# A change to a kernel

A Trainium2 kernel in raw Bass. Each change is traced through the code before it is run; then its result is given, and at the end why.

## The inputs

From the reference program:

~~~python
D_MODEL = 2048
BATCH = 1
SEQ = 256
DEPTH = 2
PLE_DIM = 256
N_EVEN = (DEPTH + 1) // 2
N_ODD = DEPTH // 2
CHUNK = 64
CONV_W = 4
EPS = 1e-6
A_DK = 128
A_WIDTH = D_MODEL // 2
A_HEADS = A_WIDTH // A_DK
A_DV = A_WIDTH // A_HEADS
A_QK = A_HEADS * A_DK
B_WIDTH = D_MODEL // 2
B_BLOCK = 128
B_BLOCKS = B_WIDTH // B_BLOCK
LRU_C = 8.0
C_DK = 128
C_DV = 256
C_WIDTH = D_MODEL
C_HEADS = C_WIDTH // C_DV
C_QK = C_HEADS * C_DK
EVEN_IN = 2 * A_QK + 2 * A_WIDTH + 2 * B_WIDTH
EVEN_MIX = A_WIDTH + B_WIDTH
ODD_IN = 2 * C_QK + 3 * C_WIDTH + 2 * C_HEADS
ODD_MIX = C_WIDTH
N_EVEN_2 = (DEPTH + 1) // 2
N_ODD_2 = DEPTH // 2
N_MEM = 256
ROPE_THETA = 500000.0
ROT_FRAC = 4
Q_BLOCK = 128
MLA_HEADS = 8
MLA_Q_RANK = 512
MLA_KV_RANK = 256
MLA_NOPE = 128
MLA_ROPE = 64
MLA_V = 128
MOBA_HEADS = 8
MOBA_DH = 128
MOBA_BLOCK = 256
MOBA_TOPK = 3
MOBA_QCHUNK = 32
SWA_HEADS = 16
SWA_KV_HEADS = 2
SWA_DH = 64
SWA_WINDOW = 128
DIL_HEADS = 6
DIL_DH = 128
MEM_HEADS = 4
MEM_DH = 128
def setup_inputs(seed=0):
    out = dict(first_inputs(seed))
    for name, value in second_inputs(seed + 1).items():
        if name != "x":
            out[name + "_2"] = value
    return out
def setup_inputs(seed=0):
    import zlib
    import numpy as np
    out = dict(_drawn_inputs(seed))
    spreads = {}
    factors = {'e_norm': 4.604,
     'a_lb_logits': 8.0,
     'a_norm': 7.356,
     'b_conv_b': 3.951,
     'b_b_r': 8.0,
     'b_b_i': 8.0,
     'o_norm': 5.548,
     'c_conv_b': 8.0,
     'c_b_i': 8.0,
     'c_norm': 8.0,
     'ple_norm': 4.487,
     'ev_norm_g_2': 8.0,
     'ev_q_norm_g_2': 8.0,
     'ev_kv_norm_g_2': 8.0,
     'ev_mem_norm_g_2': 8.0,
     'od_norm_g_2': 8.0,
     'od_sinks_2': 48.776,
     'od_mem_norm_g_2': 8.0,
     'final_norm_g_2': 7.852}
    for name, (base, spread) in spreads.items():
        noise = np.random.default_rng([zlib.crc32(name.encode()), seed]).standard_normal(out[name].shape)
        drawn = base * np.exp(spread * noise) if base else spread * noise
        out[name] = __import__('jax').numpy.asarray(drawn.astype(out[name].dtype))
    for name, factor in factors.items():
        out[name] = (out[name] * factor).astype(out[name].dtype)
    return out
~~~

## The kernel

This version passes the check below. Parts that the changes do not touch are left out, as marked.

~~~python
import numpy as np
T = 256
P = 128
D = 2048
KD = D // P
EPS = 1e-6
SLOTS = 4
RAW_SLOTS = 8
CELLS_MAX = 4
PACKED = P // 2
NEG = -1.0e30
def stage_table():
# ... lines 13 to 52 left out
def unit_cells(blocks, nb):
    n = 2 if blocks < 16 else 8 if blocks == 16 else 10
    small, more = divmod(blocks, n)
# ... lines 56 to 77 left out
        self.name, self.x, self.blocks, self.pairs, self.nb = row[:5]
# ... lines 79 to 131 left out
def build(nc, A, out):
# ... lines 133 to 138 left out
    ADD, SUB, MUL, MAX = ALU.add, ALU.subtract, ALU.mult, ALU.max
# ... lines 140 to 142 left out
    with ctx:
        def sb(name, shape, dt=F32):
            return ctx.enter_context(nc.sbuf_tensor(name, shape, dt))
        def sem(name):
            return ctx.enter_context(nc.semaphore(name))
        with nc.sbuf_tensor("oa", [P, 32, T], F32) as oa:
            pass
        xa = sb("xa", [P, 16, 2 * T], F32R)
        with nc.sbuf_tensor("ob", [P, 40, T], F32) as ob:
            pass
        xb = sb("xb", [P, 20, 2 * T], F32R)
        with nc.sbuf_tensor("os", [P, 12, T], F32) as os:
# ... lines 155 to 162 left out
        tb = sb("tb", [P, 2, T])
# ... lines 164 to 172 left out
        small = sb("small", [P, 64])
# ... lines 174 to 181 left out
        ps = ctx.enter_context(nc.psum_tensor("ps", [P, 8, 512], F32))
# ... lines 183 to 187 left out
        def spare(bank):
            return ps[:, bank, :].rearrange("p (a b) -> p a b", b=T)
        sq_next, sq_second = spare(4), spare(5)
        def level_sums(g):
            return ob[:, 8:14, :].rearrange("p a b -> p (a b)") if g == 0 else (
# ... lines 193 to 199 left out
        def wide(ap, n):
            return ap.unsqueeze(2).to_broadcast([P, n, T])
        def along(ap, n):
            return ap.unsqueeze(1).to_broadcast([P, n, T])
        x_loaded = [sem(f"x_loaded{i}") for i in range(8)]
        gain_loaded, ident_loaded = sem("gain_loaded"), sem("ident_loaded")
        cols_loaded, consts_loaded = sem("cols_loaded"), sem("consts_loaded")
        unit_loaded = [sem(f"unit_loaded{i}") for i in range(RAW_SLOTS)]
        act_rounded, unit_used = sem("act_rounded"), sem("unit_used")
        lo_pool, lo_dve = sem("lo_pool"), sem("lo_dve")
        pair_out = sem("pair_out")
        x_ready = sem("x_ready")
        sq_ready, sq_added, sums_ready = sem("sq_ready"), sem("sq_added"), sem("sums_ready")
        sq_folded = sem("sq_folded")
        var_ready, std_ready = sem("var_ready"), sem("std_ready")
        rs_ready, turned_ready, rst_ready = sem("rs_ready"), sem("turned_ready"), sem("rst_ready")
        dve_step, act_step = sem("dve_step"), sem("act_step")
        ones_set = sem("ones_set")
        stream_loaded = [sem("stream_loaded0"), sem("stream_loaded1")]
# ... lines 219 to 227 stand in the diff
        lr_conv, lr_w, lr_pre, lr_act, lr_x = (
            sem("lr_conv"), sem("lr_w"), sem("lr_pre"), sem("lr_act"), sem("lr_x"))
        lr_th, lr_a, lr_sq, lr_fix, lr_root, lr_u = (
            sem("lr_th"), sem("lr_a"), sem("lr_sq"), sem("lr_fix"), sem("lr_root"), sem("lr_u"))
        y_gate, y_done = sem("y_gate"), sem("y_done")
        g_sig = sem("g_sig")
        gained, new_h, hi_ready, gate_sum, gate_sig, h_gained = (
            sem("gained"), sem("new_h"), sem("hi_ready"), sem("gate_sum"), sem("gate_sig"), sem("h_gained"))
        cv_pre, cv_sig, cv_done = sem("cv_pre"), sem("cv_sig"), sem("cv_done")
        mg_split = sem("mg_split")
        mg_in, mg_exp, mg_lf, mg_g, mg_gcols, mg_max = (
            sem("mg_in"), sem("mg_exp"), sem("mg_lf"), sem("mg_g"), sem("mg_gcols"), sem("mg_max"))
        ml_s, ml_mask, ml_e, ml_p, ml_o, ml_h, ml_sums, ml_var, ml_std = (
            sem("ml_s"), sem("ml_mask"), sem("ml_e"), sem("ml_p"), sem("ml_o"), sem("ml_h"),
            sem("ml_sums"), sem("ml_var"), sem("ml_std"))
        ml_sq, ml_sq_sum, ml_den = sem("ml_sq"), sem("ml_sq_sum"), sem("ml_den")
        rope_loaded, kpe_ready = sem("rope_loaded"), sem("kpe_ready")
        at_s, at_neg, at_e, at_p, at_turned, at_pt, at_o, at_done = (
            sem("at_s"), sem("at_neg"), sem("at_e"), sem("at_p"), sem("at_turned"), sem("at_pt"), sem("at_o"),
            sem("at_done"))
# ... lines 248 to 254 left out
        for name, squares, additions in (("x", 8, 7), ("ple0", 8, 7), ("h1", 8, 7), ("mem", 8, 7), ("ple1", 8, 7),
                                         ("first", 16, 14), ("cq", 2, 1), ("ckv", 1, 0), ("x3", 8, 7), ("last", 8, 6)):
# ... lines 257 to 261 left out
        ZX_AT, ZX_END, n = {}, {}, 0
        for slot in range(18):
# ... lines 264 to 278 left out
        class Steps:
            def __init__(self, eng, s):
                self.eng, self.s, self.n = eng, s, 0
            def post(self, ins):
                self.n = self.n + 1
                ins.then_inc(self.s, 1)
            def wait(self):
                self.eng.wait_ge(self.s, self.n)
            def __call__(self, ins):
                self.post(ins)
                self.wait()
# ... lines 290 to 331 left out
        def wait_lo(eng, st, p, q, back=0):
# ... lines 333 to 338 left out
            last = st.pairs - 1
# ... lines 340 to 343 left out
            eng.wait_ge(lo_dve if mine else lo_pool, (p + before) * each + (count - last * each))
        block = ctx.enter_context(nc.Block())
        @block.sync
        def _(sp):
            def load(st):
                wd = A["w_" + st.name]
                def pair(p, par, units=None):
                    for q in units or range(st.upp):
                        at = sum(st.sizes[:q])
                        slot, _, n, unit, _ = unit_of(st, p, par, q)
# ... lines 354 to 358 left out
                        sp.dma_start(raw[:, slot, 0:n], src[:, at:at + n]).then_inc(unit_loaded[slot], 16)
# ... lines 360 to 391 left out
        def _(pool):
            def split(st):
                def pair(p, par, units=None):
                    for q in units or range(st.upp):
                        if (not isinstance(p, int) or p >= st.lo_from) and q in st.lo_dve:
                            continue
                        at, slot, n, unit, _ = unit_of(st, p, par, q)
# ... lines 399 to 420 left out
                def sigmoid_zb(c):
                    zb = ob[:, 32 + 2 * c:34 + 2 * c, :]
                    pool.wait_ge(z_sig, 2 + c // 2)
                    nc.gpsimd.tensor_tensor(zb, zb, ob[:, 28 + 2 * c:30 + 2 * c, :] if c < 2 else
                                            ob[:, 12 + 2 * c:14 + 2 * c, :], MUL).then_inc(z_pool, 1)
# ... lines 426 to 438 left out
        def _(pe):
            mm = nc.tensor.matmul
            def product(st, p, par, new=None, units=None):
# ... lines 442 to 457 left out
                for q in units:
                    cells, slot = st.cells(p, q), unit_of(st, p, par, q)[1]
# ... lines 460 to 508 left out
            def sums(name):
                acc, half = square_sums(name)
# ... lines 511 to 513 left out
                mm(ps[:, 7, half * T:half * T + T], ones[:, :], acc[:, 0, :], start=True, stop=True).then_inc(sums_ready, 1)
# ... lines 515 to 530 left out
            def lru_gates(n):
# ... lines 532 to 538 left out
                for j in range(2):
                    wt = (gs, pt)[j][:, :, :, :].rearrange("p a b c -> p (a b c)")
                    ins = mm(ps[:, 4 + n % 4, j * T:(j + 1) * T], wt[:, n * P:(n + 1) * P], ob[:, n, :],
# ... lines 542 to 555 left out
            def head_sums(c):
                pe.wait_ge(hn_gate, c + 1)
                if c >= 2:
                    pe.wait_ge(hn_mix, c + 1)
                for j in range(2):
                    ins = mm(ps[:, HN_BANK[c], j * T:(j + 1) * T], ones[:, :], w[:, 8 + 2 * c + j, :],
                             start=True, stop=True)
                ins.then_inc(hn_sums, 1)
            for g in range(2):
                for level in range(9):
                    n = 9 * g + level
# ... lines 567 to 577 stand in the diff
                        if level < 8:
                            for tt in range(2):
                                c, size, half = hd * T + tt * P, 2 ** level, P // 2
                                bank, at = 4 + c // 512, c % 512
                                if level == 0:
                                    ins = mm(ps[:, bank, at:at + P], k_[:, hd, tt * P:(tt + 1) * P],
                                             q_[:, hd, tt * P:(tt + 1) * P], start=True, stop=True)
                                elif level == 7:
                                    ins = mm(ps[0:half, bank, at + half:at + P], k_[:, hd, tt * P:tt * P + half],
                                             q_[:, hd, tt * P + half:(tt + 1) * P], start=True, stop=True)
                                else:
                                    for side in range(2):
                                        here = slice(side * half, (side + 1) * half)
                                        to = ps[here, bank, at + side * half:at + (side + 1) * half]
                                        queries = q_[:, hd, tt * P + side * half:tt * P + (side + 1) * half]
                                        to, queries = (ap.rearrange("p (n s) -> p n s", s=size)[:, :, size // 2:size]
                                                       for ap in (to, queries))
                                        ins = mm(to, k_[:, hd, tt * P + side * half:tt * P + (side + 1) * half], queries,
                                                 start=True, stop=True)
                                        if (hd, tt, side) == (3, 1, 0):
                                            ins.then_inc(hg_lv_out, 1)
                        else:
                            ins = mm(ps[:, 4, hd * P:(hd + 1) * P], k_[:, hd, 0:P], q_[:, hd, P:T],
                                     start=True, stop=True)
                    ins.then_inc(hg_lv_out, 1 if 1 <= level <= 6 else 2)
                    if n == 17:
                        head_sums(0)
                    for k, (p, q) in enumerate(ZX_AT[n]):
                        product(zx, p, p % 2, units=(q,))
                        if n == 17 and k == 0:
                            pe.wait_ge(hg_masked, 18)
                            head_sums(1)
                pe.wait_ge(hg_masked, 9 * g + 9)
# ... lines 611 to 662 left out
            def ml_scores(hd):
# ... lines 664 to 668 left out
                mm(ps[:, 5, :], rows_of[:, hd:hd + 1].to_broadcast([P, P]), gm_parts, start=True, stop=True).then_inc(ml_s, 1)
# ... lines 670 to 738 left out
            def attend(couples, gate, a, values_ready, memory_ready=None):
                def chunk(c):
                    p, first, last = gate_chunk(couples, c)
# ... lines 742 to 744 left out
                for c, heads in enumerate(couples):
# ... lines 746 to 748 left out
                    else:
                        p, _, last = gate_chunk(couples, c)
# ... lines 751 to 784 left out
            for b in range(2):
                pe.wait_ge(sq_ready, NORMS["last"][2] + b)
# ... lines 787 to 789 left out
        def _(act):
# ... lines 791 to 800 left out
            def rounded(st, p, q, par=None):
                at, slot, n, unit, loads = unit_of(st, p, par, q)
# ... lines 803 to 805 left out
                if st.packed:
                    af(packed_halves(slot)[0], raw[:, at, 0:n].rearrange("p (c n) -> p c n", n=PACKED),
                       ACT.Copy).then_inc(act_rounded, 1)
                    return
                af(w_hi[:, slot, 0:n], raw[:, at, 0:n], ACT.Copy).then_inc(act_rounded, 1)
# ... lines 811 to 849 left out
            def round_h(name, update, j, par, gain):
# ... lines 851 to 858 left out
                if gain is None:
                    af(x[:, ds(j * 2, 2), 0:T], hp, ACT.Copy).then_inc(hi_ready, 1)
                else:
                    for b in range(2):
                        ins = af(x[:, ds(j * 2 + b, 1), 0:T], hp[:, b:b + 1, :], ACT.Copy,
                                 scale=cols[:, ds(j * 2 + (COL_AT[gain] + b), 1)])
# ... lines 865 to 867 left out
            def gain_stream(name, j, par, src, gain):
                if not (isinstance(j, int) and j < 2):
                    act.wait_ge(x_ready, j + (XR[name] - 1))
                for b in range(2):
                    ins = af(spare(5 - par)[:, b, :], src[:, b, :], ACT.Copy,
                             scale=cols[:, ds(j * 2 + (COL_AT[gain] + b), 1)])
# ... lines 874 to 885 left out
            def x_norm(k):
                j = k - 7
                if 0 <= j < 8:
                    if j > 2:
                        act.wait_ge(sq_added, j - 2)
                    af(spare(6 + j % 2) if j else sq_sum, h[:, 2 * j:2 * j + 2, :], ACT.Square).then_inc(sq_ready, 1)
# ... lines 892 to 899 left out
            def lru_sigmoids(n):
# ... lines 901 to 904 left out
                af(ob[:, 8 + n, :], pre[:, 0:T], ACT.Sigmoid, bias=col("b_b_r", 1, n)).then_inc(lr_act, 1)
                af(pre[:, T:2 * T], pre[:, T:2 * T], ACT.Sigmoid, bias=col("b_b_i", 1, n)).then_inc(lr_act, 1)
            def ein_behind(p, par, q):
                if (p, q) == (2, 2):
                    root("x", RS_LAYER)
                if (p, q) == (3, 1):
                    act.wait_ge(par_in, 1)
                    af(small[:, 0:24], small[:, 0:24], ACT.Exp).then_inc(par_exp, 1)
# ... lines 913 to 915 left out
                if p == 9:
                    r = ob[:, 8 + q, :]
# ... lines 918 to 921 left out
                    af(ps[:, 4 + q // 2, q % 2 * T:(q % 2 + 1) * T], r, ACT.Tanh,
                       scale=small[:, 40 + q:41 + q]).then_inc(lr_th, 1)
                    act.wait_ge(lr_th, q + 1)
                    af(r, r, ACT.Exp, scale=small[:, 48 + q:49 + q]).then_inc(lr_a, 1)
                if p == 10:
                    c = q % 4
                    if q < 4:
                        act.wait_ge(lr_a, 2 * c + 2)
                        af(ob[:, 24 + 2 * c:26 + 2 * c, :], ob[:, 8 + 2 * c:10 + 2 * c, :], ACT.Square).then_inc(lr_sq, 1)
                    else:
                        act.wait_ge(lr_fix, c + 1)
                        af(ps[:, 4 + c, :], ps[:, 4 + c, :], ACT.Sqrt).then_inc(lr_root, 1)
                if p == 11 and q < 4:
                    act.wait_ge(lr_u, q + 1)
                    act.wait_ge(pair_out, STORED["ein"] + 8)
# ... lines 937 to 946 stand in the diff
                    act.wait_ge(pair_out, STORED["ein"] + 9 + c)
# ... lines 948 to 963 stand in the diff
                act.wait_ge(hg_o, g + 1)
                for k in range(2):
                    af(w[:, 8 + 4 * g + 2 * k:10 + 4 * g + 2 * k, :], spare(6 + k), ACT.Square).then_inc(hn_gate, 1)
            def y_high(src, c, k):
                af(xb[:, 2 * k:2 * k + 2, 0:T], src, ACT.Copy).then_inc(y_hi, 1)
            def head_roots(c):
                r = w[:, 8 + 2 * c:10 + 2 * c, :]
                act.wait_ge(hn_sums, c + 1)
                step(af(r, spare(HN_BANK[c]), ACT.Abs_reciprocal_sqrt, bias=small[:, 56:57], scale=1.0 / P))
                af(roots_squared(c), r, ACT.Square).then_inc(hn_std, 1)
            def keep_ple0(p):
                st = ST["ple0"]
                act.wait_ge(unit_used, st.unit0 + (p + 1) * st.upp)
                act.wait_ge(pair_out, st.pair0 + p)
                af(ob[:, 2 * p + 24:2 * p + 26, :], one_bank(st, p), ACT.Copy).then_inc(pair_out, 1)
            def ple_unit(p):
                rounded(ple0, p, 0)
            for slot in range(18):
# ... lines 982 to 989 stand in the diff
                        act.wait_ge(z_dve, 1)
                        af(ob[:, 16:20, :], ob[:, 36:40, :], ACT.Sigmoid).then_inc(z_sig, 1)
                        y_high(w[:, 32:34, :], 0, 0)
# ... lines 993 to 999 stand in the diff
                        y_high(w[:, 34:36, :], 1, 1)
                if slot == 4:
                    act.wait_ge(pair_out, STORED["einz"] + 2)
                    af(ob[:, 16:20, :], w[:, 24:28, :], ACT.Sigmoid).then_inc(z_sig, 1)
                if slot == 10:
                    act.wait_ge(pair_out, STORED["einz"] + 4)
                    af(ob[:, 28:32, :], ob[:, 32:36, :], ACT.Sigmoid).then_inc(z_sig, 1)
            act.wait_ge(pair_out, STORED["einz"] + 7)
            act.wait_ge(z_pool, 3)
            af(ob[:, 28:30, :], w[:, 28:30, :], ACT.Sigmoid).then_inc(z_sig, 1)
# ... lines 1010 to 1017 left out
            af(ob[:, 30:32, :], w[:, 30:32, :], ACT.Sigmoid).then_inc(z_sig, 1)
# ... lines 1019 to 1023 left out
            y_high(spare(HN_BANK[0]), 0, 4)
# ... lines 1025 to 1050 left out
            def keep_ple(p):
# ... lines 1052 to 1055 left out
                af(pl_of(1, p), one_bank(st, p), ACT.Copy).then_inc(pair_out, 1)
# ... lines 1057 to 1095 left out
            def gate_sigmoid(sg, p, par):
                act.wait_ge(gate_sum, p + (GS[sg.name] + 1))
                a = ps[:, banks(sg, par), 0:T]
                af(a, a, ACT.Sigmoid).then_inc(gate_sig, 1)
# ... lines 1100 to 1112 left out
            def conv_sigmoid(p, par):
# ... lines 1114 to 1116 left out
                af(sm[:, par, :, :], spare(4 + par), ACT.Sigmoid).then_inc(cv_sig, 1)
            def mg_behind(p, par, q):
                if p == 0 and q == 4:
                    conv_sigmoid(7, 1)
                if p == 0 and q == 10:
                    act.wait_ge(mg_in, 1)
                    af(w[:, 36, :], w[:, 36, :], ACT.Exp, scale=-1.0).then_inc(mg_exp, 1)
# ... lines 1124 to 1135 left out
                if p == 1 and q == 13:
                    act.wait_ge(mg_g, 2)
                    af(small[:, 0:16], ps[:, 7, 0:16], ACT.Copy).then_inc(mg_gcols, 1)
# ... lines 1139 to 1147 left out
            def head_gates(hd):
# ... lines 1149 to 1152 left out
                af(w[:, 36:38, :], oa[:, 4 * hd:4 * hd + 2, :], ACT.Sigmoid).then_inc(y_gate, 1)
# ... lines 1154 to 1156 left out
            for hd in range(8):
                gates_chunk(3 * hd)
                act.wait_ge(ml_mask, hd + 1)
                for kt in range(2):
                    af(sm[:, 0, kt, kt * P:T], sm[:, 0, kt, kt * P:T], ACT.Exp, scale=-1.0,
                       bias=small[:, 8 * kt + hd:8 * kt + hd + 1]).then_inc(ml_e, 1)
# ... lines 1163 to 1254 left out
            def attend(couples, gate, a, then):
                st = ST[gate]
                def chunk(c, start, end):
                    p, first, last = gate_chunk(couples, c)
# ... lines 1259 to 1268 left out
                for c, heads in enumerate(couples):
                    p, _, last = gate_chunk(couples, c)
# ... lines 1271 to 1324 left out
            def gain_last(j):
                act.wait_ge(sq_ready, j + (NORMS["last"][0] + 1))
                for b in range(2):
                    ins = af(h[:, ds(j * 2 + b, 1), :], h[:, ds(j * 2 + b, 1), :], ACT.Copy,
                             scale=cols[:, ds(j * 2 + (COL_AT["final_norm_2"] + b), 1)])
# ... lines 1330 to 1355 left out
        def _(dve):
            step = Steps(dve, dve_step)
            tt, ts, stt, cp = (nc.vector.tensor_tensor, nc.vector.tensor_scalar, nc.vector.scalar_tensor_tensor,
# ... lines 1359 to 1367 left out
            def lower(st, p, par):
# ... lines 1369 to 1371 left out
                for q in st.lo_dve:
                    at, slot, n, unit, _ = unit_of(st, p, par, q)
# ... lines 1374 to 1387 left out
            def take(st, p, par, dst, scale):
                tt(dst, sums_of(st, p, par), along(rs[:, scale, :], st.nb), MUL).then_inc(pair_out, 1)
# ... lines 1390 to 1403 left out
            def root(name, which, width):
                half = square_sums(name)[1]
                dve.wait_ge(sums_ready, ROOTS[name] + (2 if name in ("first", "cq") else 1))
                ts(ps[:, 6, 0:T], ps[:, 7, half * T:half * T + T], 1.0 / width, EPS, MUL, ADD).then_inc(var_ready, 1)
# ... lines 1408 to 1421 left out
            def lower_x(src, x, kt, count, gain=None):
                hi, lo = (x[:, ds(kt, 2), half * T:(half + 1) * T] for half in range(2))
                if gain is None:
                    tt(lo, src, hi.bitcast(F32), SUB).then_inc(x_ready, 1)
# ... lines 1426 to 1470 left out
            for j in range(1, 8):
                dve.wait_ge(sq_ready, j + 1)
                tt(sq_sum, sq_sum, spare(6 + j % 2), ADD).then_inc(sq_added, 1)
# ... lines 1474 to 1477 left out
            tt(w[:, 32:34, :], a, tb[:, :, :], ADD).then_inc(pair_out, 1)
# ... lines 1479 to 1484 left out
            def bounds_in():
# ... lines 1486 to 1489 left out
                ts(small[:, 16:24], small[:, 40:48], -1.0, None, MUL).then_inc(par_in, 1)
            def bounds_out():
# ... lines 1492 to 1500 left out
                ts(small[:, 48:56], small[:, 40:48], -1.0, None, MUL).then_inc(par_done, 1)
                step(tt(col("ev_norm"), col("ev_norm"), col("final_norm"), MUL))
            def convolve_block(n):
                xb_, xc = w[:, 32 + n, :], ob[:, n, :]
# ... lines 1505 to 1511 left out
                step.post(stt(xc[:, 3:T], xb_[:, 0:T - 3], tap(0), acc[:, 3:T], MUL, ADD))
                cp(xc[:, 0:3], acc[:, 0:3]).then_inc(lr_conv, 1)
            def turned_scale(n, at, count=2):
                dve.wait_ge(turned_ready, n)
                cp(rst[:, at:at + count], ps[:, 7, T:T + count]).then_inc(rst_ready, 1)
                dve.wait_ge(rst_ready, n)
            def values(name, p, scale, *runs):
# ... lines 1519 to 1521 left out
                for t in range(2):
                    at = 0
                    for k, (block, n) in enumerate(runs):
                        ins = ts(w[:, block:block + n, t * P:(t + 1) * P],
                                 ps[:, 2 * par + t, at * P:(at + n) * P].rearrange("p (a b) -> p a b", b=P),
                                 rst[:, scale + t:scale + t + 1], None, MUL)
                        at += n
                        if t == 0 or k < len(runs) - 1:
                            step.post(ins)
# ... lines 1531 to 1541 stand in the diff
                    take(ST["ein"], p, p % 2, w[:, at:at + 2, :], RS_LAYER)
                    dve.wait_ge(pair_out, STORED["ein"] + p + 1)
                if p == 1:
                    dve.wait_ge(pair_out, STORED["ein"] + 1)
                    step(tt(w[:, 32:34, :], w[:, 32:34, :], along(rs[:, RS_LAYER, :], 2), MUL))
                if p == 1:
                    bounds_in()
                if p == 2:
# ... lines 1550 to 1558 left out
                if p in (5, 7):
                    for n in range(2 * p - 10, 2 * p - 6):
                        dve.wait_ge(lr_act, 2 * n + 2)
                        tt(ig[:, n, :], ps[:, 4 + n % 4, T:2 * T], ob[:, n, :], MUL).then_inc(lr_x, 1)
                if p == 8:
                    dve.wait_ge(consts_loaded, 16 * 4)
                    step(cp(lvl[:, :, :].rearrange("p a b -> p (a b)"), ob[:, 36:40, :].rearrange("p a b -> p (a b)")))
                    dve.wait_ge(lr_x, 8)
                if p == 9:
                    for c in range(4):
                        dve.wait_ge(lr_th, 2 * c + 2)
                        dve.wait_ge(lr_sq, c + 1)
                        stt(spare(4 + c), ob[:, 24 + 2 * c:26 + 2 * c, :], 1.0, spare(4 + c), ADD, MUL).then_inc(lr_fix, 1)
                    for c in range(4):
                        dve.wait_ge(lr_root, c + 1)
                        u = ig[:, 2 * c:2 * c + 2, :]
                        tt(u, u, spare(4 + c), MUL).then_inc(lr_u, 1)
                if p == 10:
                    dve.wait_ge(lr_u, 4)
                    for c in range(4):
                        dve.wait_ge(hg_sig, c + 1)
                        qc = q[:, 2 * c:2 * c + 2, :]
                        tt(qc, qc, spare(4 + c), MUL).then_inc(hg_q, 1)
                    for n in range(4):
                        recur(n)
            for n in range(4, 6):
                recur(n)
            for c in range(4):
                dve.wait_ge(hg_sig, 5 + c)
# ... lines 1588 to 1638 stand in the diff
                if level < 8:
                    size = max(2 ** level, 1)
                    later = slice(size // 2, size)
                    nc.vector.copy_predicated(
                        am[:, 0:1024].rearrange("p (c n s) -> p c n s", c=8, s=size)[:, :, :, later],
                        lvl[:, level, :].rearrange("p (n s) -> p n s", s=size)[:, :, later].unsqueeze(1).to_broadcast(
                            [P, 8, P // size, size - size // 2]),
                        ps[:, 4:6, :].rearrange("p a b -> p (a b)").rearrange(
                            "p (c n s) -> p c n s", c=8, s=size)[:, :, :, later],
                    ).then_inc(hg_masked, 1)
                else:
                    cp(am[:, 1024:1536], ps[:, 4, :]).then_inc(hg_masked, 1)
                dve.wait_ge(hg_masked, n + 1)
            def gated_by(c):
                y = w[:, 32 + 2 * c:34 + 2 * c, :]
                dve.wait_ge(z_pool, 3 + c)
                tt(y, y, ob[:, 32 + 2 * c:34 + 2 * c, :], MUL).then_inc(z_dve, 1)
                dve.wait_ge(z_dve, c + 1)
            def results(slot):
                p = ZX_END.get(slot - 1)
                if p is not None:
                    buf, at = (w, 24) if p < 2 else (ob, 28) if p < 6 else (w, 16)
                    store("einz", buf, at, RS_LAYER, p, p + 1)
            def mixed(g, k):
                dve.wait_ge(hn_gate, 2 * g + k + 1)
                for j in range(2):
                    hd = 4 * g + 2 * k + j
                    ins = stt(w[:, hd, :], spare(6 + k)[:, j, :], col("a_norm", 1, hd), w[:, 24 + hd, :], MUL, MUL)
                    if j == 0:
                        step.post(ins)
                ins.then_inc(hn_mix, 1)
            def head_out(c):
                v, r, yc = spare(HN_BANK[c]), w[:, 8 + 2 * c:10 + 2 * c, :], w[:, 2 * c:2 * c + 2, :]
# ... lines 1672 to 1674 left out
                dve.wait_ge(hn_mix, c + 1)
                stt(v, v, -0.5 / P, yc, MUL, MUL).then_inc(hn_y, 1)
                dve.wait_ge(hn_y, c + 1)
            def y_low(src, k):
                dve.wait_ge(y_hi, k + 1)
                lower_x(src, xb, 2 * k, XR["y0"] + k + 1)
            def keep_ple(p):
                st = ST["ple0"]
                dve.wait_ge(unit_used, st.unit0 + (p + 1) * st.upp)
                cp(w[:, 2 * p + 16:2 * p + 18, :], one_bank(st, p)).then_inc(pair_out, 1)
            step(nc.vector.memset(small[:, 56:57], EPS))
# ... lines 1686 to 1714 stand in the diff
                    if g and level in (4, 6):
                        gated_by(level // 2 - 2)
                    masked(g, level)
                    if g and level == 5:
                        y_low(w[:, 32:34, :], 0)
                    if g and level == 8:
                        y_low(w[:, 34:36, :], 1)
                    if level != 7:
# ... lines 1723 to 1730 left out
            step(tt(z, z, ob[:, 30:32, :], MUL))
# ... lines 1732 to 1738 left out
            y_low(spare(HN_BANK[0]), 4)
            head_out(2)
            y_low(spare(HN_BANK[1]), 5)
# ... lines 1742 to 1744 left out
            def tail(l, x_h, x_next, gain_next, x_next_buf):
# ... lines 1746 to 1762 left out
                def gate_pair(p, par, pl=w, pl_at=16):
# ... lines 1764 to 1766 left out
                    tt(a, a, tb[:, :, :], ADD).then_inc(gate_sum, 1)
# ... lines 1768 to 1772 left out
                    step.wait()
# ... lines 1774 to 1788 left out
                late = (lambda p, par: gate_pair(p, par, ob, 24)) if l == 0 else gate_pair
# ... lines 1790 to 1804 left out
            def silu(p, par):
                dve.wait_ge(cv_sig, p + 1)
                tt(w[:, ds(p * 2, 2), :], spare(4 + par), sm[:, par, :, :], MUL).then_inc(cv_done, 1)
# ... lines 1808 to 1841 left out
            for p in range(4):
# ... lines 1843 to 1849 left out
                if p == 0:
                    dve.wait_ge(mg_g, 1)
                    step(nc.vector.tensor_tensor_scan(gm, t2, ps[:, 6, 0:T], 0.0, MUL, MAX))
                    tt(t0, gm, ps[:, 6, T:2 * T], SUB).then_inc(mg_max, 1)
# ... lines 1854 to 1856 left out
            cp(gm_parts, gms).then_inc(mg_split, 1)
            dve.wait_ge(mg_split, 2)
            tt(gm_parts[ROW_LOW:ROW_LOW + 32, :], gms[0:32, :], gm_parts[0:32, :].bitcast(F32), SUB).then_inc(mg_split, 1)
# ... lines 1860 to 1959 left out
            for k, at in ((0, 28), (1, 43)):
                half = slice(k * P // 2, (k + 1) * P // 2)
# ... lines 1962 to 2057 left out
            def attend(couples, gate, a, x_at, x_count):
# ... lines 2059 to 2062 left out
                for c, heads in enumerate(couples):
                    p, _, last = gate_chunk(couples, c)
                    gated, with_sink = last == st.upp, heads[0]["sink"] is not None
                    more = c + 1 < len(couples)
                    if gated:
                        gate = sums_of(st, p, p % 2)
# ... lines 2069 to 2166 left out
def _head(qk, v, o, mask, scale, gate=None, sink=None):
# ... lines 2168 to 2171 left out
MLA_COUPLES = _couples([
    _head([(i, 12 + i, 0, 128), (8 + i // 2, (28, 43)[i % 2], 0, 128)], (20 + i, 0, 128, 0), i, 1, 192.0 ** -0.5,
          gate=(i - 1, i) if i % 2 else None) for i in range(8)])
MOBA_COUPLES = _couples([
    _head([(i, 8 + i, 0, 128)], (16 + i, 0, 128, 0), i, 1, 128.0 ** -0.5,
          gate=(i - 1, i) if i % 2 else None) for i in range(8)] + [
    _head([(24 + i, 35 + i, 0, 128)], (39 + i, 0, 128, 0), 24 + i, None, 128.0 ** -0.5,
          gate=(24 + i - 1, 24 + i) if i % 2 else None) for i in range(4)])
OD_COUPLES = _couples([
    _head([(j, 8, 64 * g, 64)], (9, 64 * g, 64, 64 * g), j, 2, 64.0 ** -0.5, sink=j + 8 * g,
          gate=(j - 1, j) if j % 2 and g else None) for j in range(8) for g in range(2)] + [
    _head([(10 + i, 16 + i, 0, 128)], (22 + i, 0, 128, 0), 10 + i, 3, 128.0 ** -0.5,
          gate=(10 + i - 1, 10 + i) if i % 2 else None) for i in range(6)] + [
    _head([(28 + i, 32 + i, 0, 128)], (36 + i, 0, 128, 0), 28 + i, None, 128.0 ** -0.5,
          gate=(28 + i - 1, 28 + i) if i % 2 else None) for i in range(4)])
# ... lines 2187 to 2198 left out
def constants():
# ... lines 2200 to 2221 left out
    for level in range(1, 8):
        size = 2 ** level
# ... lines 2224 to 2335 left out
~~~

## The check

Each version is built for the chip and then run in the instruction-level simulator with its race detector on. The run must end, and the outputs must be finite and agree with the reference within bounds. A version can fail by a data race, a semaphore race, a deadlock, NaN or inf, wrong values, a read of memory that it has not written, or a refusal by the build. The simulator fills memory that was never written with NaN and refuses most reads of bytes that still belong to an earlier tile.

## Change 1, to the kernel above

~~~diff
--- before.py
+++ after.py
@@ -219,9 +219,9 @@
         out_stored = sem("out_stored")
         h_ready = sem("h_ready")
         par_in, par_exp, par_done = sem("par_in"), sem("par_exp"), sem("par_done")
-        hg_sig, hg_q, hg_logf, hg_qk = sem("hg_sig"), sem("hg_q"), sem("hg_logf"), sem("hg_qk")
-        hg_diff, hg_exp, hg_lv_in, hg_lv_out, hg_masked = (
-            sem("hg_diff"), sem("hg_exp"), sem("hg_lv_in"), sem("hg_lv_out"), sem("hg_masked"))
+        hg_sig, hg_q, hg_forget, hg_qk = sem("hg_sig"), sem("hg_q"), sem("hg_forget"), sem("hg_qk")
+        hg_decay, hg_late, hg_fold, hg_lv_in, hg_lv_out, hg_masked = (
+            sem("hg_decay"), sem("hg_late"), sem("hg_fold"), sem("hg_lv_in"), sem("hg_lv_out"), sem("hg_masked"))
         hg_o, hn_mix = sem("hg_o"), sem("hn_mix")
         hn_sums, hn_std, hn_gate = sem("hn_sums"), sem("hn_std"), sem("hn_gate")
         z_sig, z_pool, z_dve, y_hi, hn_y = sem("z_sig"), sem("z_pool"), sem("z_dve"), sem("y_hi"), sem("hn_y")
@@ -567,11 +567,11 @@
                     if level == 0:
                         pe.wait_ge(hg_q, 4)
                         pe.wait_ge(hg_qk, 4)
-                        pe.wait_ge(hg_logf, 8)
+                        pe.wait_ge(hg_forget, 8)
                         q_, k_ = w[:, 4 * g:4 * g + 4, :], ob[:, 4 * g:4 * g + 4, :]
                     else:
                         pe.wait_ge(hg_lv_in, 8 * g + level)
-                        q_, k_ = ob[:, 20:24, :], ob[:, 24:28, :]
+                        q_ = ob[:, 20:24, :]
                     if n:
                         pe.wait_ge(hg_masked, n)
                     for hd in range(4):
@@ -937,10 +937,16 @@
                     af(spare(4 + q), w[:, 2 * q:2 * q + 2, :], ACT.Sigmoid).then_inc(hg_sig, 1)
             stage("ein", first=2, peel=10, behind=ein_behind)
             stream("p0", 0, 0)
-            grown = ps[:, 6:8, :].rearrange("p a b -> p (a b)")
-            def decay(g, level):
-                act.wait_ge(hg_diff, 8 * g + level)
-                af(grown, grown, ACT.Exp).then_inc(hg_exp, 1)
+            def late_decays(g, level):
+                half = 2 ** (level - 2)
+                def late(ap):
+                    return ap.rearrange("p a b -> p (a b)").rearrange("p (n s) -> p n s", s=2 * half)[:, :, half:half + 1]
+                if level > 2:
+                    act.wait_ge(hg_fold, 6 * g + level - 2)
+                af(late(w[:, 8 + 4 * g:12 + 4 * g, :]), late(ps[:, 6:8, :]), ACT.Copy).then_inc(hg_late, 1)
+            def decays_in():
+                act.wait_ge(hn_mix, 2)
+                af(ps[:, 6:8, :].rearrange("p a (b c) -> p (a b) c", c=T), w[:, 12:16, :], ACT.Copy).then_inc(hg_decay, 1)
             def hgrn_inputs(p, par, q):
                 if p == 0 and 1 <= q <= 4:
                     c = q - 1
@@ -948,16 +954,19 @@
                     act.wait_ge(hg_q, c + 1)
                     af(spare(4 + c), w[:, 8 + 2 * c:10 + 2 * c, :], ACT.Sigmoid, scale=-1.0).then_inc(hg_sig, 1)
                 if p == 0 and 6 <= q <= 9:
-                    c = q - 6
-                    act.wait_ge(hg_qk, c + 1)
-                    af(spare(4 + c), w[:, 8 + 2 * c:10 + 2 * c, :], ACT.Sigmoid).then_inc(hg_sig, 1)
-                hd = 16 * p + q - 10
-                if 0 <= hd < 8:
-                    act.wait_ge(hg_sig, 9 + hd // 2)
-                    af(w[:, 8 + hd, :], spare(4 + hd // 2)[:, hd % 2, :], ACT.Ln, bias=small[:, 24 + hd:25 + hd],
-                       scale=small[:, 32 + hd:33 + hd]).then_inc(hg_logf, 1)
+                    c = (q - 4) % 4
+                    act.wait_ge(hg_qk, q - 5)
+                    af(spare(4 + (c + 2) % 4), w[:, 8 + 2 * c:10 + 2 * c, :], ACT.Sigmoid).then_inc(hg_sig, 1)
+                i = 16 * p + q - 10
+                if 0 <= i < 8:
+                    hd = (i + 4) % 8
+                    act.wait_ge(hg_sig, 9 + i // 2)
+                    gate = spare(4 + i // 2)[:, hd % 2, :]
+                    af(w[:, 8 + hd, :] if hd >= 4 else gate, gate, ACT.Identity, bias=small[:, 24 + hd:25 + hd],
+                       scale=small[:, 32 + hd:33 + hd]).then_inc(hg_forget, 1)
                 if (p, q) == (1, 6):
-                    decay(0, 1)
+                    act.wait_ge(hg_forget, 8)
+                    late_decays(0, 2)
             stage("einv", peel=2, behind=hgrn_inputs)
             zx, ple0 = ST["einz"], ST["ple0"]
             def head_squares(g):
@@ -982,8 +991,8 @@
                 g, level = divmod(slot, 9)
                 for k, (p, q) in enumerate(ZX_AT[slot]):
                     rounded(zx, p, q)
-                    if k == len(ZX_AT[slot]) - 1 and 1 <= level < 8:
-                        decay(g, level + 1)
+                    if k == len(ZX_AT[slot]) - 1 and 1 <= level <= 5:
+                        late_decays(g, level + 2)
                     if slot == 14 and k == 1:
                         act.wait_ge(pair_out, STORED["einz"] + 6)
                         act.wait_ge(z_pool, 2)
@@ -993,7 +1002,7 @@
                     if slot == 9 and k == 2:
                         head_squares(0)
                     if slot == 9 and k == 3:
-                        decay(1, 1)
+                        decays_in()
                     if slot == 17 and k == 0:
                         act.wait_ge(hg_lv_in, 16)
                         act.wait_ge(z_dve, 2)
@@ -1531,11 +1540,7 @@
                 ins.then_inc(pair_out, 1)
             def recur(n):
                 step.post(nc.vector.tensor_tensor_scan(y_lru[:, n, :], r_[:, n, :], ig[:, n, :], 0.0, MUL, ADD))
-            def log_sums(hd):
-                dve.wait_ge(hg_logf, hd + 1)
-                b_ = w[:, 8 + hd, :]
-                step.post(nc.vector.tensor_tensor_scan(b_, kept, b_, 0.0, MUL, ADD))
-            q, kk, kept = w[:, 0:8, :], ob[:, 0:8, :], tb[:, 0, :]
+            q, kk = w[:, 0:8, :], ob[:, 0:8, :]
             for p in range(12):
                 at = 32 + 2 * p if p < 4 else 2 * p - 8
                 if p:
@@ -1588,51 +1593,34 @@
                 tt(kk[:, 2 * c:2 * c + 2, :], spare(4 + c), wide(oml[:, 2 * c:2 * c + 2], 2), MUL).then_inc(hg_qk, 1)
             for n in range(6, 8):
                 recur(n)
-            step(nc.vector.memset(kept, 1.0))
-            for c in range(1, 4):
-                step.post(nc.vector.memset(kept[:, 64 * c:64 * c + 1], 0.0))
-            step.wait()
-            for hd in range(4):
-                log_sums(hd)
-            grown = ps[:, 6:8, :].rearrange("p a b -> p (a b)")
-            def differences(g, level):
-                b = w[:, 8 + 4 * g:12 + 4 * g, :].rearrange("p a b -> p (a b)")
-                size = 2 ** level
-                half = size // 2
-                ev = grown.rearrange("p (n s) -> p n s", s=size)
-                bv = b.rearrange("p (n s) -> p n s", s=size)
-                n = 1024 // size
-                if level <= 6:
-                    mid = bv[:, :, half - 1:half].to_broadcast([P, n, half])
-                    step.post(tt(ev[:, :, half:size], bv[:, :, half:size], mid, SUB))
-                    ins = tt(ev[:, :, 0:half], mid, bv[:, :, 0:half], SUB)
-                elif level == 7:
-                    step.post(cp(ev[:, :, 64:128], bv[:, :, 64:128]))
-                    ins = tt(ev[:, :, 0:64], bv[:, :, 63:64].to_broadcast([P, n, 64]), bv[:, :, 0:64], SUB)
-                else:
-                    def last(c):
-                        return bv[:, :, 64 * c + 63:64 * c + 64].to_broadcast([P, n, 64])
-                    step.post(cp(ev[:, :, 128:192], bv[:, :, 128:192]))
-                    step.post(tt(ev[:, :, 192:256], bv[:, :, 192:256], last(2), ADD))
-                    step.post(tt(ev[:, :, 64:128], last(1), bv[:, :, 64:128], SUB))
-                    step(tt(ev[:, :, 0:64], last(0), bv[:, :, 0:64], SUB))
-                    ins = tt(ev[:, :, 0:64], ev[:, :, 0:64], last(1), ADD)
-                ins.then_inc(hg_diff, 1)
-            def scaled(g, level):
-                qg, kg = w[:, 4 * g:4 * g + 4, :], ob[:, 4 * g:4 * g + 4, :]
-                dve.wait_ge(hg_exp, 8 * g + level)
-                if level > 1:
-                    dve.wait_ge(hg_lv_out, 2 * (9 * g + level))
-                elif g:
+            decays = ps[:, 6:8, :].rearrange("p a b -> p (a b)")
+            def first_queries(g):
+                if g:
                     dve.wait_ge(hg_lv_out, 18)
-                size = 2 ** level
-                def halves(ap):
-                    return ap.rearrange("p a b -> p (a b)").rearrange("p (n s) -> p n s", s=size)
-                lh, rh_, e = slice(0, size // 2), slice(size // 2, size), ps[:, 6:8, :]
-                step.post(tt(halves(ob[:, 20:24, :])[:, :, rh_], halves(qg)[:, :, rh_], halves(e)[:, :, rh_], MUL))
-                tt(halves(ob[:, 24:28, :])[:, :, lh], halves(kg)[:, :, lh], halves(e)[:, :, lh],
-                   MUL).then_inc(hg_lv_in, 1)
+                f = w[:, 12:16, :] if g else ps[:, 6:8, :].rearrange("p a (b c) -> p (a b) c", c=T)
+                tt(ob[:, 20:24, :], w[:, 4 * g:4 * g + 4, :], f, MUL).then_inc(hg_lv_in, 1)
+                dve.wait_ge(hg_lv_in, 8 * g + 1)
+            def carried(g, level):
+                half = 2 ** (level - 2)
+                def blocks(ap):
+                    return ap.rearrange("p (n s) -> p n s", s=2 * half)
+                def flat(ap):
+                    return blocks(ap.rearrange("p a b -> p (a b)"))
+                qb, kb, f = flat(ob[:, 20:24, :]), flat(ob[:, 4 * g:4 * g + 4, :]), blocks(decays)
+                dve.wait_ge(hg_lv_out, 2 * (9 * g + level))
+                if g and level == 2:
+                    dve.wait_ge(hg_decay, 1)
+                early, late = f[:, :, 0:1], f[:, :, half:half + 1]
+                shape = [P, 512 // half, half]
+                step.post(tt(qb[:, :, half:2 * half], qb[:, :, half:2 * half], early.to_broadcast(shape), MUL))
+                tt(kb[:, :, 0:half], kb[:, :, 0:half], late.to_broadcast(shape), MUL).then_inc(hg_lv_in, 1)
+                if level < 8:
+                    dve.wait_ge(hg_late, 5 * g + level - 1)
+                    tt(early, early, blocks(w[:, 8 + 4 * g:12 + 4 * g, :].rearrange("p a b -> p (a b)"))[
+                        :, :, half:half + 1], MUL).then_inc(hg_fold, 1)
+                    dve.wait_ge(hg_fold, 6 * g + level - 1)
                 dve.wait_ge(hg_lv_in, 8 * g + level)
+                step.wait()
             def masked(g, level):
                 n, am = 9 * g + level, level_sums(g)
                 dve.wait_ge(hg_lv_out, 2 * (n + 1))
@@ -1686,29 +1674,25 @@
             step(nc.vector.memset(level_sums(0)[:, 0:1024], 0.0))
             dve.wait_ge(hg_q, 4)
             dve.wait_ge(hg_qk, 4)
-            dve.wait_ge(hg_logf, 8)
-            differences(0, 1)
+            dve.wait_ge(hg_forget, 8)
+            first_queries(0)
             streamed("p0", 0, 0, None, xs, 0)
             values("einv", 0, RST_X, (16, 4))
-            for hd in range(4, 8):
-                log_sums(hd)
-            step.wait()
             values("einv", 1, RST_X, (20, 4))
             for g in range(2):
                 if g:
                     step(nc.vector.memset(level_sums(1)[:, 0:1024], 0.0))
+                    first_queries(1)
                     dve.wait_ge(hg_o, 1)
                     dve.wait_ge(z_pool, 2)
                     for k in range(2):
                         mixed(0, k)
                     dve.wait_ge(hn_mix, 2)
-                    differences(1, 1)
                 masked(g, 0)
                 for level in range(1, 9):
-                    scaled(g, level)
-                    if level < 8:
-                        differences(g, level + 1)
-                    else:
+                    if level > 1:
+                        carried(g, level)
+                    if level == 8:
                         results(9 * g + 7)
                     if level == 1:
                         results(9 * g)
~~~

### Trace

1. The diff, hunk by hunk.
- Semaphores: `hg_logf`, `hg_diff` and `hg_exp` go. `hg_forget`, `hg_decay`, `hg_late` and `hg_fold` come.
- PE: level 0 waits `hg_forget` 8. From level 1 only `q_` is rebound, to `ob[:, 20:24, :]`, and `k_` stays `ob[:, 4g:4g+4, :]`.
- ACT: `decay` becomes `late_decays` (PSUM banks 6 and 7 into `w[8+4g:12+4g]`) and `decays_in` (`w[12:16]` into banks 6 and 7).
- `hgrn_inputs`: the sigmoids change the order of their sources, and `Ln` becomes `Identity`, giving f itself.
- ACT slots: `late_decays(g, level + 2)` for levels 1 to 5, and `decays_in()` at slot 9.
- DVE: `log_sums`, `differences` and `scaled` become `first_queries` and `carried`. The latter multiplies `ob[20:24]` and `ob[4g:4g+4]` in place.
- DVE driver: `first_queries(1)` comes before the `hg_o` wait.

2. Forget gates. For q=6..9, c is 2,3,0,1, the banks are 4,5,6,7, and the waits are `hg_qk` 1,2,3,4. Each wait covers the DVE read of that bank's previous sigmoid. For i=0..3, hd is 4..7, the source is banks 4 and 5 and the output is w[12..15]. For i=4..7, hd is 0..3, in place in banks 6 and 7. The `hg_sig` waits 9..12 match the four new sigmoids after the eight earlier ones. w[12] is overwritten only after its sigmoid read it.

3. Arithmetic. Level 1 needs q·f on odd positions and plain k, which `first_queries` and the unchanged `k_` give. Level 2 has half=1: position 3 of a block of 4 gets f3·f2, and key 0 gets f1. The fold sets f0 to f0·f1. Level 3 has half=2: positions 2,3 take the product of 0,1, and keys 0,1 take the product of 2,3. Level 8 has half=64: queries 64..127 of each 128 take the first 64-product, and keys the second. The folds at levels 2..7 produce these products. The values are right if the order holds.

4. Counts. `hg_lv_in`: 1 + 7 = 8 per g, so PE's `8 * g + level` fits. `hg_fold`: 6 per g; `late_decays(1, 3)` waits 7, the first fold of g=1. `hg_late`: g=0 gives levels 2..7 = 6, g=1 gives 3..7 = 5. The wait `5 * g + level - 1` is 6 at (1,2), where w[12:16] already holds f, 7 at (1,3) and 11 at (1,7). All are reachable.

5. Does a cycle form? ACT at slot 1 waits fold 1, which needs DVE level 2, which needs `hg_lv_out` 4, posted by PE before its slot-1 products. `decays_in` waits `hn_mix` 2, which needs `hn_gate` from `head_squares(0)`, one k earlier. No cycle appears in the printed lines.

6. Banks 6 and 7 for g=1. ACT overwrites what `mixed(0, k)` read. Only the j=1 instruction increments `hn_mix`, but DVE is a strict FIFO and j=0 precedes it. The write is ordered.

7. Can ACT and DVE read banks 6 and 7 together? `late_decays(0, 2)` and `first_queries(0)` both start from `hg_forget` 8 with no order between them. The Trainium skill's PSUM page counts two readers on different engines in one bank and quadrant as a collision, reads against reads included. `carried(g, L)` against `late_decays(g, L)` has the same form: the `hg_late` wait stands only before the fold. Whether the detector reports read pairs is not shown, so this stays a possible second fault of the same class.

8. In-place keys against PE. `carried(g, level)` waits `hg_lv_out` at `2 * (9 * g + level)`. At (0,2) that is 4: levels 0 and 1, two increments each, are finished. PE's reads of `k_` up to level−1 therefore precede each DVE write. That direction closes.

9. Who else writes the key buffer? Previously PE read the keys in `ob[4:8]` only at level 0, and the last reader of those keys was DVE's `scaled(1, 8)`, whose increment makes `hg_lv_in` 16. Now PE reads `k_` at every level. At n=17 it reads `k_[:, hd, 0:P]`, that is `ob[4..7, 0:128]`.
`ob` is allocated as [P, 40, 256] F32 and released with `pass`. Then `xb` is allocated as [P, 20, 512] F32R. Both are 40960 bytes per partition from the same place, so `xb[j]` covers `ob[2j]` and `ob[2j+1]`.

10. The slot-17 line is `y_high(w[:, 34:36, :], 1, 1)`, which writes `xb[:, 2:4, 0:T]`. That is words 1024..1279 and 1536..1791, exactly `ob[4]` and `ob[6]`. These are the keys of g=1 for heads 0 and 2.

11. Is this write ordered after PE's level 8? Before it stand `act.wait_ge(hg_lv_in, 16)` and `act.wait_ge(z_dve, 2)`. The sixteenth `hg_lv_in` is the end of `carried(1, 8)`, the same increment that releases PE's level-8 matmuls through `hg_lv_in` `8 * 1 + 8`. `z_dve` 2 comes from `gated_by(1)` at DVE level 6, earlier still. PE's other wait, `hg_masked` 17, was posted by `masked(1, 7)` before `carried(1, 8)`. Both engines are freed by one event: PE to read `ob[4]` and `ob[6]`, ACT to overwrite them.

12. Could `rounded(zx, p, q)` just before it supply the order? Its wait lines are left out. The slot-17 products come after the level-8 matmuls in PE's stream, and k == 0 is the first unit rounded in that slot. With `SLOTS = 4`, reusing a weight slot needs only a product of an earlier PE slot, before level 8. No printed line makes ACT wait for `hg_lv_out` 36 or `hg_masked` 18.

13. Other aliases. `y_high(w[:, 32:34, :], 0, 0)` at slot 14 and `y_low(..., 0)` at level 5 of g=1 touch `ob[0:4]`, keys of g=0, finished since `hg_lv_out` 18. `y_low(w[:, 34:36, :], 1)` follows `masked(1, 8)`, which waits `hg_lv_out` 36, so it is safe. Only the ACT write at slot 17 is uncovered.

14. Weighing. Counts and algebra hold, and no operand looks illegal. The kept wait on `hg_lv_in` 16 protected a DVE reader that has been replaced by a PE reader starting at that same value. An unordered ACT write against a PE read of `ob[4]` and `ob[6]` exists on every schedule as a missing edge. A race detector should report it before any value comparison. The read pairs of step 7 fall in the same class. The forecast is a data race.

Verdict before the run: it fails with a data race (chance of passing: 7 in 100).

### Result

The version failed with a data race.

~~~text
PsumBankConflict: PSUM bank conflict (core 0): Activation READ(ps) and the earlier DVE READ(ps) both use PSUM bank 6, partitions 0-31, and nothing orders them: the earlier instruction is DVE instruction #173 and engine Activation is only synchronized with DVE instructions through #168.
Prior Instruction I-23270 : DVE TensorTensor wait:S[hg_forget]>=8 out=[dt.float32@ob_set+5120:[[10240, 128], [1, 1024]]] in=[dt.float32@w_set:[[11264, 128], [1, 1024]], dt.float32@ps_set+3072:[[4096, 128], [1, 1024]]] op=AluOpType.mult  update:S[hg_lv_in]++1
Current Instruction I-17828 : ACT Activation wait:S[hg_forget]>=8 out=[dt.float32@w_set+2049:[[11264, 128], [2, 512]]] in=[dt.float32@ps_set+3073:[[4096, 128], [2, 512]], 0, 1, 0] func=ActivationFunctionType.Copy  update:S[hg_late]++1
~~~

## Trying a fix

Step 7: DVE #173, `first_queries(0)`, and `late_decays(0, 2)` both read bank 6 after `hg_forget` 8. One read must wait for the other, in `carried` too; ACT waited for DVE here before. Steps 9 to 11 show `y_high` needing `hg_lv_out` 36.

~~~diff
--- before.py
+++ after.py
@@ -967,4 +967,5 @@
                 if (p, q) == (1, 6):
                     act.wait_ge(hg_forget, 8)
+                    act.wait_ge(hg_lv_in, 1)
                     late_decays(0, 2)
             stage("einv", peel=2, behind=hgrn_inputs)
@@ -1005,5 +1006,5 @@
                         decays_in()
                     if slot == 17 and k == 0:
-                        act.wait_ge(hg_lv_in, 16)
+                        act.wait_ge(hg_lv_out, 36)
                         act.wait_ge(z_dve, 2)
                         y_high(w[:, 34:36, :], 1, 1)
@@ -1611,4 +1612,6 @@
                 if g and level == 2:
                     dve.wait_ge(hg_decay, 1)
+                if level < 8:
+                    dve.wait_ge(hg_late, 5 * g + level - 1)
                 early, late = f[:, :, 0:1], f[:, :, half:half + 1]
                 shape = [P, 512 // half, half]
@@ -1616,5 +1619,4 @@
                 tt(kb[:, :, 0:half], kb[:, :, 0:half], late.to_broadcast(shape), MUL).then_inc(hg_lv_in, 1)
                 if level < 8:
-                    dve.wait_ge(hg_late, 5 * g + level - 1)
                     tt(early, early, blocks(w[:, 8 + 4 * g:12 + 4 * g, :].rearrange("p a b -> p (a b)"))[
                         :, :, half:half + 1], MUL).then_inc(hg_fold, 1)
~~~

Each ACT read of banks 6 and 7 now falls after the previous DVE access and before `carried` reads. The slot-17 write follows PE's last key read, which precedes the slot-17 products. The earlier `hg_late` wait needs only ACT slot level-2, so no cycle shows. The counts stay reachable. A fault in left-out lines, or a same-engine hazard at the in-place fold, is the remaining risk; passing is more likely than not. Chance of passing: 77 in 100.

The patched version failed with a data race.

~~~text
RaceCondition: Single-core race (core 0)
WRITE(ps) without proper synchronization with prior op READ(ps) which is DVE instruction #189, but this WRITE is only synchronized with DVE instructions through #188.
Prior Instruction I-23310 : DVE TensorTensor wait:S[hg_late]>=2 out=[dt.float32@ob_set+5122:[[10240, 128], [4, 256], [1, 2]]] in=[dt.float32@ob_set+5122:[[10240, 128], [4, 256], [1, 2]], dt.float32@ps_set+3072:[[4096, 128], [4, 256], [0, 2]]] op=AluOpType.mult  update:S[dve_step]++1
Current Instruction I-23312 : DVE TensorTensor out=[dt.float32@ps_set+3072:[[4096, 128], [4, 256]]] in=[dt.float32@ps_set+3072:[[4096, 128], [4, 256]], dt.float32@w_set+2050:[[11264, 128], [4, 256]]] op=AluOpType.mult  update:S[hg_fold]++1
~~~

### A second try, on top of the first

The run shows the reported read pair gone and no collision reported; another fault that it hid now shows. Both instructions are in `carried(0, 3)`: DVE #189, the query product waiting `hg_late` 2, reads `early` at `ps_set+3072` stride 4, each value broadcast over two elements. Two instructions later the fold writes those same 256 words. The product increments `dve_step`, but `step.wait()` stands only after the fold, as in change 1's `carried`, so the write is synchronized only through #188. Queue order, which step 6 relied on, is not enough for this detector. The wait on `hg_lv_in`, covering the key product, also stands after the fold. Both waits have to stand before `if level < 8`; the one wait on `hg_fold` then still closes the fold.

~~~diff
--- before.py
+++ after.py
@@ -1618,10 +1618,10 @@
                 step.post(tt(qb[:, :, half:2 * half], qb[:, :, half:2 * half], early.to_broadcast(shape), MUL))
                 tt(kb[:, :, 0:half], kb[:, :, 0:half], late.to_broadcast(shape), MUL).then_inc(hg_lv_in, 1)
+                dve.wait_ge(hg_lv_in, 8 * g + level)
+                step.wait()
                 if level < 8:
                     tt(early, early, blocks(w[:, 8 + 4 * g:12 + 4 * g, :].rearrange("p a b -> p (a b)"))[
                         :, :, half:half + 1], MUL).then_inc(hg_fold, 1)
                     dve.wait_ge(hg_fold, 6 * g + level - 1)
-                dve.wait_ge(hg_lv_in, 8 * g + level)
-                step.wait()
             def masked(g, level):
                 n, am = 9 * g + level, level_sums(g)
~~~

The fold now follows completion of both products, so its write to `early` cannot meet their reads. Both waits count increments already issued by DVE itself, so no cycle or unreachable count arises. At level 8 they still close both products. The remaining risk is another unordered pair at a later level or in g=1; the printed chains through `hg_fold`, `hg_late` and `hg_decay` appear closed. Chance of passing: 85 in 100.

The patched version passed the check.

The pass confirms the patched orders together; a chip was not tried. It cures both messages. "Both waits have to stand" is too strong: the key product reads `late`, which the fold leaves alone, so `hg_lv_in` there adds order. Step 6 rests on the completed j=1 increment, not on bare queue order. "needs only ACT slot level-2" fails at level 2 of g=0, which needs `(1, 6)` of `einv`. The slot-17 wait was not tested alone.

## Why change 1 failed

Two rules decide. By the Trainium skill's PSUM page, two engines may not be in one bank and quadrant at once, reads against reads included. The replaced kernel alternated: `decay` waited `hg_diff`, and `scaled` waited `hg_exp`.

The second rule is the detector's, shown by the second run: for two compute instructions on DVE, queue order alone does not order a write after an earlier read of the same words, here a read through a broadcast. The write needs a wait that covers that read's completion, or an explicit drain. Before the change, the `hg_lv_in` wait that ended `scaled` stood before the next `differences` wrote the banks. In `carried` the fold came ahead of that wait.

A chip would be harmed if the accesses of the two engines overlapped: that page measures error 1004 and mostly wrong data for colliding readers. For the second fault no such harm is shown: the read comes first in DVE's in-order queue, with the key product between it and the fold. The last patch may therefore do no more than meet the detector's rule. This kernel on a chip is not run.

The trace in hindsight. The forecast was right, but its main cause is not the reported one. Step 7 holds the reported pair, ranked second. It left open whether read pairs are reported; the first message settles that they are.

Step 14 forecast a data race, which is right, but put the `ob[4]`/`ob[6]` write first. Its sentence "A race detector should report it before any value comparison" is neither confirmed nor refuted for that write, since no run reached it unpatched. The counts in steps 2, 4, 9 and 10 recompute correctly.

No step looked at the fold against the query product's read of the same words, both on DVE; the second run showed that race.

Steps 9 to 11 describe a likely further race, which no message confirms. The patched version waits `hg_lv_out` 36 there, which covers PE's level 8, so it lacks that fault.

Step 12 rested on left-out lines of `rounded`.

To carry over. When a change lets a second engine read PSUM banks that another engine also reads, check for an order between the two reads, since one shared start semaphore gives none. When a buffer's last reader moves from one engine to another, recheck every wait that guards its overwriting. When a value is updated in place after an earlier instruction reads it, check that a wait that covers that read, or an explicit drain, comes before the update, on the same engine too; the pair reported here had a broadcast read.
